# A change to a kernel

A Trainium2 kernel in Tile. Each change is traced through the code before it is run; then its result is given, and at the end why.

## The inputs

From the reference program:

~~~python
D_MODEL = 1024
BATCH = 1
SEQ = 1024
DEPTH = 1
CONV_W = D_MODEL // 2
N_HEADS = 8
HEAD_DIM = (D_MODEL - CONV_W) // N_HEADS
ATTN_W = N_HEADS * HEAD_DIM
IN_COLS = 3 * CONV_W + 3 * ATTN_W
CONV_K = 3
D_FF = 2816
PLE_DIM = 256
DILATED_PAIRS = ((128, 1), (512, 4), (2048, 16))
BLOCK = 128
EPS = 1e-6
CHUNK = 64
Q_BLOCK = 128
HEAD_DIM_2 = 64
MIX_WIDTH = D_MODEL
A_WIDTH = MIX_WIDTH // 2
B_WIDTH = MIX_WIDTH - A_WIDTH
A_HEADS = A_WIDTH // HEAD_DIM_2
B_HEADS = B_WIDTH // HEAD_DIM_2
KV_LATENT = 128
IDX_HEADS = 4
IDX_DIM = 32
TOPK_MAX = 256
NUM_BUCKETS = 32
MAX_DISTANCE = 128
ROPE_BASE = 10000.0
RMS_EPS = 1e-6
GN_EPS = 1e-5
FFN_HIDDEN = ((-(-(8 * D_MODEL) // 3) + 255) // 256) * 256
IN_SIZES = [A_WIDTH, KV_LATENT, IDX_HEADS * IDX_DIM, IDX_DIM, IDX_HEADS,
            B_WIDTH, B_WIDTH, B_WIDTH, B_WIDTH]
IN_WIDTH = sum(IN_SIZES)
IN_OFFSETS = [int(o) for o in np.cumsum(IN_SIZES)[:-1]]
_drawn_inputs = setup_inputs
def setup_inputs(seed=0):
    out = dict(first_inputs(seed))
    for name, value in second_inputs(seed + 1).items():
        if name != "x":
            out[name + "_2"] = value
    return out
def setup_inputs(seed=0):
    import zlib
    import numpy as np
    out = dict(_drawn_inputs(seed))
    spreads = {}
    factors = {'conv_b': 8.0,
     'ffn_conv_b': 8.0,
     'g_ple': 7.038,
     'norm1_w_2': 4.484,
     'q_norm_w_2': 8.0,
     'k_norm_w_2': 8.0,
     'kv_norm_w_2': 8.0,
     'rel_bias_2': 8.0,
     'ret_gn_w_2': 8.0,
     'ret_gn_b_2': 8.0,
     'norm2_w_2': 5.919}
    for name, (base, spread) in spreads.items():
        noise = np.random.default_rng([zlib.crc32(name.encode()), seed]).standard_normal(out[name].shape)
        drawn = base * np.exp(spread * noise) if base else spread * noise
        out[name] = __import__('jax').numpy.asarray(drawn.astype(out[name].dtype))
    for name, factor in factors.items():
        out[name] = (out[name] * factor).astype(out[name].dtype)
    return out
~~~

## The kernel

This version passes the check below. Parts that the changes do not touch are left out, as marked.

~~~python
from contextlib import ExitStack
import concourse.bass as bass
from concourse import mybir
F32 = mybir.dt.float32
F32R = mybir.dt.float32r
I32 = mybir.dt.int32
BF16 = mybir.dt.bfloat16
AF = mybir.ActivationFunctionType
OP = mybir.AluOpType
AX = mybir.AxisListType
PSUM = bass.MemoryType.PSUM
DRAM = bass.MemoryType.DRAM
T = 1024
D = 1024
# ... lines 15 to 17 left out
HALF = (slice(0, 512), slice(512, 1024))
BIG = 1.0e30
class Cycle:
    def __init__(self, items):
        self.items, self.n = items, 0
    def __call__(self):
        self.n += 1
        return self.items[(self.n - 1) % len(self.items)]
class Ctx:
    def __init__(self, tc, ctx, n_units):
        self.tc, self.nc = tc, tc.nc
        self.sb = ctx.enter_context(tc.tile_pool(name="sb", bufs=1))
        self.small = ctx.enter_context(tc.tile_pool(name="small", bufs=4))
        self.ps = ctx.enter_context(tc.tile_pool(name="ps", bufs=1, space=PSUM))
        self.dr = ctx.enter_context(tc.tile_pool(name="dr", bufs=1, space=DRAM))
        self.free_units = [self.sb.ring(4096, name=f"u{i}") for i in range(n_units)]
        self.taken = {}
        self.wraw = [self.take() for _ in range(2)]
        self.whi = [self.take() for _ in range(4)]
        self.wlo = [self.take() for _ in range(4)]
        self.wn, self.early = 0, []
        self.bank = [self.ps.tile([128, 512], F32, name=f"m{i}") for i in range(8)]
        self.ring = Cycle(self.bank)
    def take(self):
        u = self.free_units.pop(0)
        self.n_taken = getattr(self, "n_taken", 0) + 1
# ... lines 44 to 49 stand in the diff
        for u in us:
            if isinstance(u, (list, tuple)):
                self.give(*u)
            else:
                self.free_units.append(self.taken.pop(id(u))[0])
    def slot(self):
        i = self.wn
        self.wn += 1
        return self.wraw[i % 2], self.whi[i % 4], self.wlo[i % 4]
    def load(self, src, cols=1024):
        s = self.slot()
        self.nc.sync.dma_start(s[0][:, :cols], src)
        return s
    def weights(self, src, cols=1024, eng=None):
        raw, hi, lo = self.early.pop(0) if self.early else self.load(src, cols)
        self.split(raw[:, :cols], hi[:, :cols], lo[:, :cols], eng)
        return hi.bitcast(F32R), lo.bitcast(F32R)
    def split(self, x, hi, lo, eng=None):
        self.nc.scalar.activation(hi.bitcast(F32R), x, AF.Copy)
        (eng or self.nc.vector).tensor_tensor(lo.bitcast(F32R), x, hi, OP.subtract)
def mm3(nc, out, w, a, first, last, skip=False):
    nc.tensor.matmul(out, w[0], a[0], start=first, stop=False, skip_group_check=skip)
    nc.tensor.matmul(out, w[0], a[1], start=False, stop=False, skip_group_check=skip)
    nc.tensor.matmul(out, w[1], a[0], start=False, stop=last, skip_group_check=skip)
# ... lines 74 to 79 left out
class Norm:
    def __init__(self, c, nfeat, gain, eps):
        self.c, self.nfeat, self.gain, self.eps = c, nfeat, gain, eps
        self.acc = None
        self.seen = [False, False]
    def add(self, x, h, tmp=None):
        c, s = self.c, HALF[h]
        if not self.seen[h]:
            self.seen[h] = True
            self.acc = c.take() if self.acc is None else self.acc
            c.nc.scalar.activation(self.acc[:, s], x[:, s], AF.Square)
            return
        t = c.take() if tmp is None else tmp
        c.nc.scalar.activation(t[:, s], x[:, s], AF.Square)
        c.nc.vector.tensor_tensor(self.acc[:, s], self.acc[:, s], t[:, s], OP.add)
        if tmp is None:
            c.give(t)
    def rstd(self, hs, ring):
        c = self.c
        nc = c.nc
        p, b = ring(), ring()
        n = 4 * len(hs)
        for j in range(n):
            o = hs[j // 4] * 512 + j % 4 * 128
            nc.tensor.matmul(p[:, j:j + 1], self.acc[:, o:o + 128], c.ones, start=True, stop=True)
        r = rsqrt(c, p[:, 0:n], n, 1.0 / self.nfeat, self.eps)
        for j in range(n):
# ... lines 107 to 112 stand in the diff
        c.nc.vector.scalar_tensor_tensor(t[:, s], x[:, s], self.gain[:, k:k + 1], rb, OP.mult, OP.mult)
        c.split(t[:, s], hi[:, s], lo[:, s], eng)
        c.give(t)
    def apply(self, xs, his, los, h, ring, rb=None):
        c = self.c
        rb = self.rstd((h,), ring)[0] if rb is None else rb
        for k, x in enumerate(xs):
            self.one(x, k, his[k], los[k], h, rb, c.nc.gpsimd if k % 2 else c.nc.vector)
        if h == 1:
            c.give(self.acc)
def pairs(his, los):
    return [(a.bitcast(F32R), b.bitcast(F32R)) for a, b in zip(his, los)]
def cols(p, s):
    return (p[0][:, s], p[1][:, s])
def conv_taps(nc, dst, src, w0, w1, s=slice(0, T)):
    for w, d in ((w1, 1), (w0, 2)):
        o = slice(max(s.start, d), s.stop)
        i = slice(o.start - d, o.stop - d)
        nc.vector.scalar_tensor_tensor(dst[:, o], src[:, i], w, dst[:, o], OP.mult, OP.add)
def ple_load(c, a):
    nc = c.nc
    c.pu, c.pw = c.takes(2), [c.slot() for _ in range(2)]
    src = a["w_ple_proj"].rearrange("u p (k e) -> u p k e", k=2)
    def p(h):
        for k in range(2):
            nc.sync.dma_start(c.pu[k][:, HALF[h]], a["pT"][k][:, HALF[h]])
    def w(u, half):
        nc.sync.dma_start(c.pw[u][0].rearrange("p (k e) -> p k e", k=2)[:, :, half], src[u][:, :, half])
    p(0)
    w(0, slice(0, 256))
    setup(c, a)
    p(1)
    w(0, slice(256, 512))
    c.x0 = c.takes(8)
    for k in range(8):
        nc.sync.dma_start(c.x0[k][:, HALF[0]], a["xT"][k][:, HALF[0]])
    w(1, slice(0, 512))
def ple_proj(c, a, ring):
    nc = c.nc
    ph, pl = c.takes(2), c.takes(2)
    def split_p(h):
        for k in range(2):
            c.split(c.pu[k][:, HALF[h]], ph[k][:, HALF[h]], pl[k][:, HALF[h]])
    def split_w(u, e):
        v = [t.rearrange("p (k e) -> p k e", k=2)[:, :, e] for t in c.pw[u]]
        c.split(*v)
    split_p(0)
    split_w(0, slice(0, 256))
    split_p(1)
    split_w(0, slice(256, 512))
    acts = pairs(ph, pl)
    w0 = c.load(a["w_qkv"][2][0])
# ... lines 165 to 192 left out
def token_major(c, src, acts, ring, evac, n=256, eng=None):
# ... lines 194 to 209 left out
def qkv_group(c, a, g, acts, ring):
# ... lines 211 to 215 left out
    def put(dst, scale, eps):
        def evac(b, q):
            us = units(dst)
            r = head_rms(c, b, 8, scale, eps).rearrange("p (t x h) -> p t x h", x=2, h=2)
            for x in range(2):
                o = us[x][:, q * 256:(q + 1) * 256].rearrange("p (t h d) -> p t h d", t=2, h=2)
                i = b.rearrange("p (t x h d) -> p t x h d", t=2, x=2, h=2)[:, :, x]
                nc.vector.tensor_tensor(o, i, r[:, :, x, :].unsqueeze(3).to_broadcast([128, 2, 2, 64]), OP.mult)
        return evac
# ... lines 225 to 260 left out
def pack_pair(c, src, hp, gain, hi, lo, ring, both=()):
# ... lines 262 to 278 left out
class Attention:
    def __init__(self, c):
        self.c = c
        self.s, self.tr, self.out = Cycle(c.bank[2:5]), Cycle(c.bank[5:7]), Cycle(c.bank[7:8])
        self.st = {}
        self.first = Cycle(c.bank[5:8])
    def logits(self, hp, qi):
# ... lines 286 to 290 left out
        ps = c.takes(2)
        for e, r in enumerate(self.low_rows):
# ... lines 293 to 295 left out
            for c0 in range(0, n, 512):
# ... lines 297 to 300 left out
                lo = r2[:, c0 // 512:c0 // 512 + 1]
# ... lines 302 to 306 left out
    def values(self, hp, qi):
        c, nc = self.c, self.c.nc
        ps = self.st.pop((hp, qi))
# ... lines 310 to 339 left out
    def run(self, filler, rates):
        units = [(h, q) for h in range(4) for q in range(8)]
        pk, due = None, 0.0
        for i in range(len(units) + 1):
            if i < len(units):
                hp, qi = units[i]
                if qi == self.pack_at and hp < 3:
                    pk = self.pack(hp + 1)
                self.logits(hp, qi)
            due += rates[min(i // 8, 3)]
            while due >= 1.0:
                next(filler, None)
                due -= 1.0
            if i:
                self.values(*units[i - 1])
            if pk is not None:
                next(pk, None)
class Attention1(Attention):
    low_rows = ROWS
    def __init__(self, c, a, ring):
        super().__init__(c)
        self.a, self.ring, self.pack_at = a, ring, 3
        self.packs = {}
        self.tabs = {}
        self.norm, self.late = Norm(c, 512, c.vec["g_out_attn"], 1e-6), []
# ... lines 365 to 371 left out
    def operands(self, hp):
        return self.packs[hp]
# ... lines 374 to 383 left out
    def sums(self):
        for y, half in self.late:
            self.norm.add(y, half)
        self.late = None
    def finish(self, hp, half, o, rb):
# ... lines 389 to 396 left out
        else:
            self.late.append((c.ya[hp], half))
        if half:
            c.give(*self.packs[hp], c.v[hp])
def mixer1(c, a, h, xs, proj, norm_x):
    acts = pairs(*h)
    ring = Cycle(c.bank[0:2])
    tabs = c.takes(2)
    c.tab = Cycle(tabs)
    c.q, c.k, c.v, c.ya = {}, {}, {}, {}
    c.yc = [c.dr.tile([128, 1024], F32, name=f"yc{j}") for j in range(4)]
    def fill():
        yield from first
        norm_c = Norm(c, 512, c.vec["g_out_conv"], 1e-6)
        cv = conv_branch(c, a, acts, ring, norm_c)
        g1 = qkv_group(c, a, 1, acts, ring)
# ... lines 413 to 418 left out
        yield from out_conv(c, a, ring, xs, norm_c, at)
        while len(c.ya) < 4:
            yield
        ya.extend(c.ya[i] for i in range(4))
        hi.extend(c.takes(4))
        lo.extend(c.takes(4))
        at.norm.apply(ya, hi, lo, 0, ring)
        yield
        yield from out_part(c, a["w_out"][1], pairs(hi, lo), ring, xs, (0,), norm, ws=ws, store=c.xf)
    norm, ws = Norm(c, D, c.vec["g_ffn"], 1e-6), {}
    ya, hi, lo = [], [], []
    first = qkv_group(c, a, 0, acts, ring)
    for i in range(17):
        next(first)
        if i in (1, 3):
            next(norm_x)
        if i >= 1:
            next(proj, None)
    filler = fill()
    at = Attention1(c, a, ring)
    for _ in at.pack(0):
        next(filler)
    at.run(filler, (2.08, 2.2, 2.5, 2.68))
    c.give(tabs)
    for _ in filler:
        pass
    ops = Operands(c, 4)
    at.norm.apply(ya, hi, lo, 1, c.ring)
    c.give(ya)
    ops.first(norm, xs, norm.rstd((0,), c.ring)[0])
    quads = Quads(c, ops, hidden_pairs(a["w_gate"], a["w_up"]))
# ... lines 450 to 458 stand in the diff
    rb = n.rstd((0, 1), ring)
    c.give(n.acc)
    for j in range(4):
        yc, p, l = c.takes(3)
        hi.append(p)
        lo.append(l)
        nc.sync.dma_start(yc, c.yc[j])
# ... lines 466 to 470 left out
    at.sums()
    yield from out_part(c, a["w_out"][0], pairs(hi, lo), ring, xs, (0, 1), load=a["xT"])
    c.give(hi, lo)
def out_part(c, src, acts, ring, xs, halves, norm=None, load=None, ks=range(4), ws=None, store=None):
    nc = c.nc
    n = len(ks)
    for u in range(4):
        if ws is None:
            w = c.weights(src[u][:, ks[0] * 256:(ks[0] + n) * 256], cols=n * 256)
        else:
            if u not in ws:
                ws[u] = c.weights(src[u])
            w = cols(ws[u], slice(ks[0] * 256, (ks[0] + n) * 256))
        for m in range(2):
            if load is not None:
                xs.append(c.take())
                nc.sync.dma_start(xs[-1], load[2 * u + m])
            for h in halves:
                b, s = ring(), HALF[h]
                for i in range(n):
                    mm3(nc, b, cols(w, slice(i * 256 + m * 128, i * 256 + m * 128 + 128)), cols(acts[ks[i]], s),
# ... lines 492 to 494 left out
                if store is not None:
                    nc.sync.dma_start(store[2 * u + m][:, s], x[:, s])
                if norm is not None:
                    norm.add(x, h)
                yield
ORDER = (1, 2, 6, 7, 5, 4, 3)
LO, HI = slice(0, 512), slice(512, 1024)
class Operands:
    def __init__(self, c, n):
        self.c, self.n = c, n
        self.u = {p: [None] * n for p in ORDER}
    def put(self, p, j, x, eng=None):
        t = self.u[p][j] = self.c.take()
        self.c.split(x, t[:, LO], t[:, HI], eng)
# ... lines 509 to 517 stand in the diff
        c = self.c
        self.gain, self.xs = norm.gain, xs
        self.t = c.takes(self.n)
        for j, t in enumerate(self.t):
# ... lines 522 to 601 stand in the diff
        if p == 2:
            return w0[:, HI]
        if p == 6:
            s = self.s[n] = c.take()
            tt(s[:, LO], w1[:, LO], w1[:, HI], OP.add)
            tt(s[:, HI], s[:, LO], w0[:, LO], OP.subtract)
            return s[:, HI]
        if p == 7:
            tt(w1[:, LO], w0[:, LO], w1[:, LO], OP.subtract)
            return w1[:, LO]
        if p == 5:
            return self.s[n][:, LO]
        if p == 4:
            return w1[:, HI]
        tt(w0[:, HI], w0[:, HI], self.s[n][:, HI], OP.subtract)
        return w0[:, HI]
    def product(self, p, bank, u):
        n = self.acts.n
        for j in range(n):
            w = tuple(u[:, o + j * 128:o + j * 128 + 128].bitcast(F32R) for o in (0, 512))
            mm3(self.c.nc, bank, w, self.acts.parts(p, j), p in (1, 2, 7) and j == 0, j == n - 1,
# ... lines 623 to 639 stand in the diff
        elif p == 5:
            tt(t[1][:, HI], bank, t[1][:, HI], OP.add)
        elif p == 4:
            tt(t[1][:, LO], bank, t[1][:, LO], OP.add)
    def gate(i, g, cc):
        def evac(p, bank):
            collect(g, p, bank)
            if conv:
                if p == 3:
                    nc.scalar.activation(g[0][:, HI], bank, AF.Copy)
                if p in (4, 3):
                    e = 1 if p == 4 else 0
                    f = 2 * i + e
                    cw, cb = conv
                    y = c.take()
# ... lines 655 to 659 left out
                    cc[e] = y
            else:
                if p == 2:
                    nc.scalar.activation(g[0][:, LO], g[0][:, LO], AF.Silu)
                    cc[0] = g[0]
                elif p == 4:
                    nc.scalar.activation(g[1], g[1], AF.Silu)
                    cc[1] = g[1]
                elif p == 3:
                    nc.scalar.activation(g[0][:, HI], bank, AF.Silu)
        return evac
    def up(i, u, cc):
# ... lines 672 to 678 stand in the diff
            if p == 4:
                tt(u[1], u[1], cc[1], OP.mult)
                nc.sync.dma_start(hd[i][:, 512:1024], u[1][:, LO])
                nc.sync.dma_start(hd[i][:, 3072:3584], u[1][:, HI])
                c.give(cc[1])
            elif p == 3:
                tt(u[0][:, HI], bank, cc[0][:, HI], OP.mult)
                c.give(cc[0])
                d, e = c.takes(2)
                tt(e[:, LO], u[0][:, HI], u[0][:, LO], OP.subtract)
                tt(d[:, LO], u[1][:, HI], e[:, LO], OP.subtract)
                tt(d[:, HI], u[1][:, HI], u[0][:, HI], OP.subtract)
                nc.sync.dma_start(hd[i][:, 1024:2048], d)
                tt(e[:, HI], u[1][:, LO], d[:, LO], OP.subtract)
                nc.sync.dma_start(hd[i][:, 2048:3072], e)
                c.give(d, e, u)
        return evac
    jobs = []
# ... lines 697 to 822 stand in the diff
            b = c.ring()
            for k in range(NK):
                mm3(nc, b, cols(w, slice(k * 128, k * 128 + 128)), cols(acts[k], s), k == 0, k == NK - 1)
            nc.scalar.activation(sg[:, s], b, AF.Sigmoid)
            nc.gpsimd.tensor_tensor(sg[:, s], sg[:, s], pp[:, s], OP.mult)
            nc.vector.tensor_tensor(xs[m][:, s], xs[m][:, s], sg[:, s], OP.add)
            c.give(pp, sg)
            nc.sync.dma_start(c.xd[m][:, s], xs[m][:, s])
            norm.add(xs[m], hh)
        norm.apply(xs, *h, hh, c.ring)
    return h
def block1(c, a):
    proj = ple_proj(c, a, Cycle(c.bank[2:5]))
    h = []
# ... lines 837 to 846 stand in the diff
    n = Norm(c, D, gain, 1e-6)
    for k in range(8):
        n.add(xs[k], 0)
        if k % 2:
            next(filler, None)
    rb, = n.rstd((0,), Cycle(c.bank[6:8]))
    next(filler, None)
    his, los = c.takes(8), c.takes(8)
    h += his, los
    n.apply(xs, his, los, 0, c.ring, rb)
# ... lines 857 to 859 left out
    ring = Cycle([c.bank[6], c.bank[5]])
    rb, = n.rstd((1,), ring)
    yield
    n.apply(xs, his, los, 1, ring, rb)
    c.give(xs)
    yield
class TopK:
    BY_DVE, BY_ACT = (7, 4, 2), (6, 5, 3)
    NONE = -3.0e38
    def __init__(self, c, ikp, iqp, iw):
        self.c, self.ikp, self.iqp, self.iw = c, ikp, iqp, iw
        u = c.takes(5)
        self.units = u
        self.s = {7: u[0], 6: u[1][:, 0:896], 5: u[2][:, 0:768], 4: u[3][:, 0:640], 2: u[3][:, 640:1024],
                  3: u[4][:, 0:512], 0: u[4][:, 512:640], 1: u[4][:, 640:896]}
        self.m0 = c.takes(2)
        self.bank = Cycle(c.bank[4:8])
    def last(self, i):
        w = 256 if i else 128
        o = (i % 4) * 256 + 256 - w
        return self.m0[i // 4][:, o:o + w]
    def run(self):
        c, nc = self.c, self.c.nc
        for i in (0, 1):
            n = 128 * (i + 1)
            m = self.last(i)
            nc.gpsimd.memset(m, 0.0)
            nc.gpsimd.memset(m[0:64, n - 64:n], BIG)
        for i in self.BY_DVE + self.BY_ACT:
            yield from self.score(i)
        c.give(self.index_units)
        yield from self.bisect()
        for i in (2, 3, 4, 5, 6, 7):
            yield from self.mask(i)
# ... lines 894 to 919 left out
        self.T, self.cg = t[:, 24:30], t[:, 30:36]
# ... lines 921 to 969 left out
    def mask(self, i):
        c, nc = self.c, self.c.nc
        j = (self.BY_DVE + self.BY_ACT).index(i)
        tau, need = self.T[:, j:j + 1], self.cg[:, j:j + 1]
# ... lines 974 to 984 left out
class Latent:
    def __init__(self, c):
        self.c = c
        self.ck, self.iq = c.takes(2)
        self.ikwu = c.take()
        self.ikw = self.ikwu[:, 0:288].rearrange("p (t e) -> p t e", t=8)
    def product(self, a, acts, ring):
        c, nc = self.c, self.c.nc
        w = [c.weights(a["w2_latent"][i, :, :(3, 3, 2)[i] * 292], cols=(3, 3, 2)[i] * 292) for i in range(3)]
        for t in range(8):
            b = ring()[:, 0:292]
            tok = slice(t * 128, t * 128 + 128)
            for k in range(NK):
                wk = cols(w[k // 3], slice((k % 3) * 292, (k % 3 + 1) * 292))
                ah, al = cols(acts[k], tok)
                nc.tensor.matmul(b, ah, wk[0], start=k == 0, stop=False)
                nc.tensor.matmul(b, ah, wk[1], start=False, stop=False)
                nc.tensor.matmul(b, al, wk[0], start=False, stop=k == NK - 1)
            nc.scalar.activation(self.ck[:, tok], b[:, 0:128], AF.Copy)
            nc.vector.tensor_copy(self.iq[:, tok], b[:, 128:256])
            nc.vector.tensor_copy(self.ikw[:, t], b[:, 256:292])
            yield
    def index(self, ring):
# ... lines 1008 to 1022 left out
        for u in range(3):
            x = c.take()
            for t in range(2):
                i = 2 + 2 * u + t
                xv = x[:, t * 512:(t + 1) * 512].rearrange("p (h s e d) -> p h s e d", h=4, s=2, e=2)
                src = self.iq[:, i * 128:(i + 1) * 128].rearrange("p (h d) -> p h d", h=4).unsqueeze(2) \
# ... lines 1029 to 1045 left out
    def keys(self, a, ring):
# ... lines 1047 to 1065 left out
        for h in range(2):
# ... lines 1067 to 1074 left out
            s4 = sq[:, 0:256].rearrange("p (t d) -> p t d", t=4)
# ... lines 1076 to 1095 left out
class Retention:
    def __init__(self, c, a, g):
        self.c, self.a, self.g = c, a, g
        self.qkv = c.dr.tile([8, 128, 768], F32, name=f"qkv{g}")
    def put(self, i, t0, src):
        dst = self.qkv[t0:t0 + 2, :, 256 * i:256 * i + 256].rearrange("t p e -> p t e")
        self.c.nc.sync.dma_start(dst, src.rearrange("p (t e) -> p t e", t=2))
# ... lines 1103 to 1130 left out
    def run(self, ring, yd):
# ... lines 1132 to 1137 left out
        def operands(t):
            x, tr = c.takes(2)
            nc.sync.dma_start(x[:, 0:768], self.qkv[t])
            q, k, v = (x[:, 256 * i:256 * i + 256] for i in range(3))
            b = ring()
            for p in range(2):
                pr = slice(p * 128, p * 128 + 128)
                nc.tensor.transpose(b[:, pr], q[:, pr], c.ident)
                nc.tensor.transpose(b[:, 256 + p * 128:384 + p * 128], k[:, pr], c.ident)
            nc.scalar.activation(tr[:, 0:512], b, AF.Copy)
            if t:
                nc.gpsimd.tensor_tensor(tr[:, 512:768], tr[:, 0:256], gq, OP.mult)
            if t < 7:
                nc.gpsimd.tensor_tensor(k, k, gk, OP.mult)
            return x, tr
# ... lines 1153 to 1168 left out
        for t in range(8):
# ... lines 1170 to 1203 left out
            if t < 7:
# ... lines 1205 to 1208 left out
                for p in range(2):
                    for e in range(2):
                        r = tops[e]
                        ps = sb[r, p * 128 + e * 64:p * 128 + e * 64 + 64]
# ... lines 1213 to 1218 left out
            s4 = st[0].rearrange("p (h d) -> p h d", h=4)
# ... lines 1220 to 1231 left out
class Attention2(Attention):
    low_rows = (slice(0, 128), slice(0, 128))
    def __init__(self, c, lat, ring):
        super().__init__(c)
        self.lat, self.ring, self.pack_at = lat, ring, 5
        self.packs, self.hi, self.lo = {}, [], []
# ... lines 1238 to 1241 left out
    def operands(self, hp):
        return self.packs[hp], (self.lat.kh, self.lat.kh), self.lat.kl
# ... lines 1244 to 1269 left out
    flip, rb = oh[:, 512:640], oh[:, 640:1024]
# ... lines 1271 to 1293 left out
def mix(*streams):
    total = max(n for _, n in streams)
    done = [0] * len(streams)
# ... lines 1297 to 1307 left out
def block2(c, a, h, out):
    nc = c.nc
    acts = pairs(*h)
    ring, side, six = Cycle(c.bank[0:2]), Cycle(c.bank[2:4]), Cycle(c.bank[2:8])
# ... lines 1312 to 1337 left out
        for hh in range(2):
# ... lines 1339 to 1359 left out
    hi, lo, xs = [], [], []
    def fill():
        yield from queries(1)
        c.give(*h)
        for j in range(4):
            t, p, l = c.takes(3)
            nc.sync.dma_start(t, yd[j])
            c.split(t, p, l)
            hi.append(p)
            lo.append(l)
            c.give(t)
        yield from out_part(c, a["w_out_2"][1], pairs(hi, lo), ring, xs, (0, 1), load=c.xd)
        c.give(hi, lo)
        yield from out_part(c, a["w_out_2"][0], pairs(at.hi[0:2], at.lo[0:2]), ring, xs, (0,), ks=(0, 1))
        while len(at.hi) < 4:
            yield
        yield from out_part(c, a["w_out_2"][0], pairs(at.hi, at.lo), ring, xs, (0,), norm, ks=(2, 3), ws=ws, store=c.xf)
        rb.extend(norm.rstd((0,), ring))
    p0, latent, first = r0.products(acts, ring), lat.product(a, acts, ring), first_gate()
    for _ in chain((latent, 4), (first, 1), (latent, 4), (first, 2)):
# ... lines 1380 to 1382 left out
    tk = lat.tk.run()
    for _ in mix((p0, 19), (tk, 23), (keys, 4), (t5_tables(c, a, side), 3)):
        pass
    for _ in mix((r1.products(acts, ring), 24), (tk, 11), (r0.run(six, yd), 34)):
# ... lines 1387 to 1389 left out
    for _ in mix((chain((queries(0), 8), (gated, 2)), 10), (tk, 10), (r1.run(six, yd), 34)):
        pass
    c.give(c.decay, c.gtab)
    c.t5 = c.takes(2)
    for u in range(2):
        nc.sync.dma_start(c.t5[u], c.t5d[u])
    at = Attention2(c, lat, ring)
    for _ in mix((at.pack(0), 2), (gated, 4), (tk, 4)):
        pass
    at.masks = tk
    norm, ws, rb = Norm(c, D, c.vec["norm2_w_2"], 1e-6), {}, []
    filler = fill()
    at.run(filler, (1.57, 1.3, 1.17, 1.38))
    for _ in filler:
        pass
    c.give(lat.kh, lat.kl, lat.v, lat.tk.units, lat.tk.m0, c.t5)
    ops = Operands(c, 4)
    ops.first(norm, xs, rb[0])
    quads = Quads(c, ops, hidden_pairs(a["w_gate_2"], a["w_up_2"]))
# ... lines 1409 to 1417 stand in the diff
        ("ret_gn_b_2", 4), ("norm2_w_2", 8), ("gchunk", 4)]
def setup(c, a):
    nc = c.nc
    c.ident = c.sb.tile([128, 128], F32, name="ident")
    nc.sync.dma_start(c.ident, a["ident"])
    c.den = c.sb.tile([128, 64], F32, name="den")
    c.state = c.sb.tile([128, 2, 64], F32, name="state")
    c.yss = c.sb.tile([128, 64], F32, name="yss")
    nv = sum(n for _, n in VECS)
    vt = c.sb.tile([128, nv], F32, name="vecs")
    nc.sync.dma_start(vt, a["vecs"])
    c.vec, o = {}, 0
    for name, n in VECS:
        c.vec[name] = vt[:, o:o + n]
# ... lines 1432 to 1437 left out
    nc.vector.tensor_scalar(c.qg, c.vec["q_norm_g"], -1.0, None, OP.mult)
    c.qg2 = c.sb.tile([128, 1], F32, name="qg2")
    nc.vector.tensor_scalar(c.qg2, c.vec["q_norm_w_2"], -1.0, None, OP.mult)
    c.gchunk = c.vec["gchunk"]
def body(tc, a, out):
    with ExitStack() as ctx:
        c = Ctx(tc, ctx, 51)
        ple_load(c, a)
        c.xd = [c.dr.tile([128, 1024], F32, name=f"xd{m}") for m in range(8)]
        c.xf = [c.dr.tile([128, 1024], F32, name=f"xf{m}") for m in range(8)]
        block2(c, a, block1(c, a), out)
def tiles_fm(w, width=128):
    import numpy as np
    K, M = w.shape
    return np.ascontiguousarray(w.reshape(K // 128, 128, M // width, width).transpose(2, 1, 0, 3)).reshape(
        M // width, 128, K // 128 * width)
def fcols(v, n=None):
    import numpy as np
    return np.ascontiguousarray(v.reshape(-1, 128).T)
def prep(i):
    import numpy as np
    i = {k: np.asarray(v) for k, v in i.items()}
    o = {}
    o["xT"] = np.ascontiguousarray(i["x"][0].T).reshape(8, 128, 1024)
    o["pT"] = np.ascontiguousarray(i["p"][0, 0].T).reshape(2, 128, 1024)
# ... lines 1463 to 1478 left out
    v.update({"norm1_w_2": fcols(i["norm1_w_2"][0]), "q_norm_w_2": np.tile(i["q_norm_w_2"][0], 2)[:, None],
              "k_norm_w_2": np.tile(i["k_norm_w_2"][0], 2)[:, None], "kv_norm_w_2": fcols(i["kv_norm_w_2"][0]),
              "ret_gn_w_2": fcols(i["ret_gn_w_2"][0]), "ret_gn_b_2": fcols(i["ret_gn_b_2"][0]),
              "norm2_w_2": fcols(i["norm2_w_2"][0])})
# ... lines 1483 to 1571 left out
~~~

## The check

Each version is built for the chip and then run in the instruction-level simulator with its race detector on. The run must end, and the outputs must be finite and agree with the reference within bounds. A version can fail by a data race, a semaphore race, a deadlock, NaN or inf, wrong values, a read of memory that it has not written, or a refusal by the build. The simulator fills memory that was never written with NaN and refuses most reads of bytes that still belong to an earlier tile. Tile gives a tile its slot at its first write; tiles of one tag take their slots in the order in which the code first writes them, while other ready work may be reordered; a deadlock over slots is found when the kernel is built. The race detector takes semaphore waits and drains, with what follows from them, as order. Queue order serves between TensorE's matmuls and transposes, except in the row-tile case below; on another engine it does not order a compute instruction's write after an earlier compute instruction's read, whatever the distance. It also counts as data races, when nothing orders them, two engines on one PSUM bank and 32-partition quadrant, reads included; two matmuls from different row tiles of one tiling mode into one bank and quadrant; and two Pool instructions in which different Q7 cores both read or both write the same 16 partitions, the cores being counted from each operand's start partition. A wait on an engine's compute instruction covers its earlier compute instructions. Most reads of SBUF or PSUM bytes last written under another tensor's name are refused, padding included.

## Change 1, to the kernel above

~~~diff
--- before.py
+++ after.py
@@ -44,6 +44,9 @@
         t = u.tile([128, 1024], F32, name=f"t{self.n_taken}")
         self.taken[id(t)] = (u, t)
         return t
+    def take_last(self):
+        self.free_units.insert(0, self.free_units.pop())
+        return self.take()
     def takes(self, n):
         return [self.take() for _ in range(n)]
     def give(self, *us):
@@ -107,6 +110,10 @@
             nc.tensor.transpose((b, p)[j // 4][:, j % 4 * 128:j % 4 * 128 + 128],
                                 r[:, j:j + 1].to_broadcast([128, 128]), c.ident)
         return (b, p)[:len(hs)]
+    def last(self, ring):
+        rb, = self.rstd((1,), ring)
+        self.c.give(self.acc)
+        return rb
     def one(self, x, k, hi, lo, h, rb, eng):
         c, s = self.c, HALF[h]
         t = c.take()
@@ -450,9 +457,7 @@
     for _ in out_part(c, a["w_out"][1], pairs(hi, lo), c.ring, xs, (1,), norm, ws=ws, store=c.xf):
         pass
     c.give(hi, lo)
-    rb = norm.rstd((1,), c.ring)[0]
-    c.give(norm.acc)
-    return quads, rb
+    return quads, norm.last
 def out_conv(c, a, ring, xs, n, at):
     nc = c.nc
     hi, lo = [], []
@@ -509,9 +514,6 @@
     def parts(self, p, j):
         t = self.u[p][j]
         return t[:, LO].bitcast(F32R), t[:, HI].bitcast(F32R)
-    def give(self):
-        for ts in self.u.values():
-            self.c.give(ts)
     def scaled(self, out, x, k, rb):
         self.c.nc.vector.scalar_tensor_tensor(out, x, self.gain[:, k:k + 1], rb, OP.mult, OP.mult)
     def first(self, norm, xs, rb):
@@ -522,80 +524,90 @@
             for k, p, s in ((j, 1, LO), (j + self.n, 2, HI)):
                 self.scaled(t[:, s], xs[k][:, LO], k, rb)
                 self.put(p, j, t[:, s], c.nc.gpsimd)
-    def second(self, rb):
+    def second(self, rb, then):
         c = self.c
         tt = c.nc.vector.tensor_tensor
         self.t2 = c.takes(self.n)
-        for j, (t, v) in enumerate(zip(self.t, self.t2)):
+        for j, v in enumerate(self.t2):
             for k, s in ((j, LO), (j + self.n, HI)):
                 self.scaled(v[:, s], self.xs[k][:, HI], k, rb)
                 c.give(self.xs[k])
+            then(j)
+        for j, (t, v) in enumerate(zip(self.t, self.t2)):
             tt(t[:, LO], v[:, LO], t[:, LO], OP.subtract)
             d = c.take()
             tt(d[:, LO], v[:, HI], t[:, LO], OP.subtract)
             tt(t[:, HI], t[:, HI], d[:, LO], OP.subtract)
-            self.put(6, j, d[:, LO], c.nc.gpsimd if j % 2 == 0 else None)
+            self.put(6, j, d[:, LO])
             c.give(d)
     def rest(self, p):
         c = self.c
         for j, (t, v) in enumerate(zip(self.t, self.t2)):
             if p == 7:
                 c.nc.vector.tensor_tensor(v[:, LO], v[:, HI], v[:, LO], OP.subtract)
-                self.put(7, j, v[:, LO], c.nc.gpsimd)
+                self.put(7, j, v[:, LO])
             elif p == 5:
-                self.put(5, j, t[:, LO], c.nc.gpsimd if j % 2 else None)
+                self.put(5, j, t[:, LO])
             else:
                 x = t if p == 4 else v
-                self.put(p, j, x[:, HI], c.nc.gpsimd if j % 2 else None)
+                self.put(p, j, x[:, HI])
                 c.give(x)
 class Quads:
-    GROUP = 3
+    GROUP = 4
     def __init__(self, c, acts, srcs):
         self.c, self.acts, self.srcs = c, acts, srcs
         self.ring = [t for p in zip(c.whi, c.wlo) for t in p]
         c.give(c.wraw)
         g = range(self.GROUP)
-        self.steps = [(n, p) for ps in ((1, 2), (6,), (7,)) for n in g for p in ps]
-        self.steps += [(n, p) for n in g for p in (5, 4, 3)]
+        self.steps = [(n, p) for ps in ((1, 2), (6,)) for n in g for p in ps]
+        self.steps += [(n, p) for i in g[::2] for p in (7, 5, 4, 3) for n in (i, i + 1)]
         self.steps += [(n, p) for n in range(self.GROUP, len(srcs)) for p in ORDER]
         self.raw, self.s, self.ops, self.done = {}, {}, [], 0
         for n in g:
-            self.load(n)
-    def load(self, n):
+            self.load(n, 0, c.take())
+    def load(self, n, i, t):
+        self.raw.setdefault(n, []).append(t)
+        self.c.nc.sync.dma_start(t, self.srcs[n][i])
+    def loads(self, n):
         if n < len(self.srcs):
-            self.raw[n] = self.c.takes(2)
-            for t, src in zip(self.raw[n], self.srcs[n]):
-                self.c.nc.sync.dma_start(t, src)
+            for i in range(2):
+                self.load(n, i, self.c.take())
     def prep(self, upto):
         while self.done < min(len(self.steps), upto):
             n, p = self.steps[self.done]
-            if (n, p) == (0, 5):
-                self.load(self.GROUP)
+            if (n, p) == (3, 3):
+                self.loads(self.GROUP)
             elif p == 1 and n >= self.GROUP:
-                self.load(n + 1)
+                self.loads(n + 1)
             u = self.ring[self.done % 8]
             self.c.split(self.operand(n, p), u[:, LO], u[:, HI])
             if p == 3:
                 self.c.give(self.raw.pop(n), self.s.pop(n))
             self.ops.append(u)
             self.done += 1
-    def run(self, jobs, rb):
-        c = self.c
-        self.prep(2 * self.GROUP)
-        self.acts.second(rb)
-        late, banks = [7, 5, 4, 3], {}
+    def run(self, jobs, rstd, last):
+        c, g = self.c, self.GROUP
+        self.prep(2 * g)
+        late, banks = {2 * g + 1: 7, 3 * g: 5, 3 * g + 2: 4, 3 * g + 4: 3}, {}
         for i, (n, p) in enumerate(self.steps):
-            self.prep(i + 8)
-            if late and n == 0 and p in (6, 7, 5, 4):
-                self.acts.rest(late.pop(0))
+            if i == 2 * g:
+                self.acts.second(rstd(Cycle([banks[0][1], banks[1][1]])),
+                                 lambda j: self.load(j, 1, c.take_last()))
+            if i >= 2 * g:
+                self.prep(i + 8)
+            if i in late:
+                self.acts.rest(late[i])
             if n not in banks:
                 banks[n] = c.ring(), c.ring()
             bank = banks[n][0 if p in (1, 6, 5, 3) else 1]
             self.product(p, bank, self.ops.pop(0))
+            if n == len(jobs) - 1:
+                c.give(self.acts.u.pop(p))
+                last(p, self)
             jobs[n](p, bank)
-        c.wraw = c.takes(2)
     def operand(self, n, p):
-        c, (w0, w1) = self.c, self.raw[n]
+        c, (w0, *rest) = self.c, self.raw[n]
+        w1 = rest[0] if rest else None
         tt = c.nc.vector.tensor_tensor
         if p == 1:
             return w0[:, LO]
@@ -623,17 +635,18 @@
                 skip=p not in (1, 2, 7))
 def hidden_pairs(w_gate, w_up):
     return [(w[2 * i], w[2 * i + 1]) for i in range(NFF // 2) for w in (w_gate, w_up)]
-def ffn(c, quads, rb, w_down, xd, norm, conv=None, out=None):
+def ffn(c, quads, rstd, w_down, xd, norm, conv=None, out=None):
     nc = c.nc
     tt = nc.vector.tensor_tensor
     hd = c.dr.tile([11, 128, 3584], F32, name="hd" + ("2" if out is not None else ""))
     def collect(t, p, bank):
         if p == 1:
-            t += c.takes(2)
+            t.append(c.take())
             nc.scalar.activation(t[0][:, LO], bank, AF.Copy)
         elif p == 2:
             tt(t[0][:, LO], bank, t[0][:, LO], OP.add)
         elif p == 6:
+            t.append(c.take())
             nc.scalar.activation(t[1][:, LO], bank, AF.Copy)
         elif p == 7:
             nc.scalar.activation(t[1][:, HI], bank, AF.Copy)
@@ -672,7 +685,7 @@
         first = []
         def evac(p, bank):
             collect(u, p, bank)
-            if 0 in cc and p in (2, 4) and not first:
+            if 0 in cc and p in (2, 4, 3) and not first:
                 first.append(p)
                 tt(u[0][:, LO], u[0][:, LO], cc[0][:, LO], OP.mult)
                 nc.sync.dma_start(hd[i][:, 0:512], u[0][:, LO])
@@ -697,126 +710,145 @@
     for i in range(11):
         cc = {}
         jobs += gate(i, [], cc), up(i, [], cc)
-    quads.run(jobs, rb)
-    quads.acts.give()
-    return down(c, hd, w_down, xd, norm, out)
-def down(c, hd, w_down, xd, norm, out):
-    nc = c.nc
-    tt = nc.vector.tensor_tensor
-    n = 11
-    a, b = c.bank[0:4], c.bank[4:8]
-    xs, s4, kept = {}, [], {}
-    def raw(src, width=1024):
-        t = c.take()
-        nc.sync.dma_start(t[:, :width], src)
+    second = Down(c, hd, w_down, xd, norm, out)
+    quads.run(jobs, rstd, second.ahead)
+    return second.run()
+class Down:
+    N = 11
+    def __init__(self, c, hd, w_down, xd, norm, out):
+        self.c, self.hd, self.w, self.xd, self.norm, self.out = c, hd, w_down, xd, norm, out
+        self.a, self.b = c.bank[0:4], c.bank[4:8]
+        self.seq = [(s, j) for s in range(len(STAGES)) for j in range(self.N)]
+        self.xs, self.s4, self.kept, self.x, self.v, self.loaded = {}, [], {}, {}, {}, 0
+    def dma(self, t, src):
+        self.c.nc.sync.dma_start(t, src)
         return t
-    def loads(stage, j):
-        o = sum(len(s) for s in STAGES[:stage]) * 512
-        x = raw(hd[j][:, o:o + 512 * len(STAGES[stage])], 512 * len(STAGES[stage]))
+    def ahead(self, p, quads):
+        c = self.c
+        if p == 1:
+            self.ring_x = Cycle(c.takes(6))
+            self.load(2)
+        elif p == 6:
+            self.load(3)
+            o = quads.done % 8
+            self.ring = Cycle(c.takes(4) + quads.ring[o:] + quads.ring[:o])
+    def load(self, upto):
+        c = self.c
+        while self.loaded < min(upto, len(self.seq)):
+            stage, j = self.seq[self.loaded]
+            need = 2 if stage in (1, 2) else 1
+            if len(self.x) + len(self.v) + need > len(self.ring_x.items):
+                return
+            self.loaded += 1
+            o = sum(len(s) for s in STAGES[:stage]) * 512
+            width = 512 * len(STAGES[stage])
+            if stage == 0:
+                self.kept[j] = self.dma(c.take(), self.w[j][0])
+            elif stage < 3:
+                self.v[stage, j] = self.dma(self.ring_x(), self.w[j][1])
+            x = self.ring_x()
+            self.dma(x[:, :width], self.hd[j][:, o:o + width])
+            self.x[stage, j] = x[:, :width]
+    def parts(self, x):
+        h, l = self.ring(), self.ring()
+        n = x.shape[1]
+        self.c.split(x, h[:, :n], l[:, :n])
+        return h, l
+    def operands(self, stage, j):
+        c = self.c
+        tt = c.nc.vector.tensor_tensor
+        x, v = self.x.pop((stage, j)), self.v.pop((stage, j), None)
         if stage == 0:
-            kept[j] = raw(w_down[j][0])
-            return x, None
-        return x, raw(w_down[j][1]) if stage < 3 else None
-    def load_x(m, halves):
-        xs[m] = xs.get(m) or c.take()
-        nc.sync.dma_start(xs[m][:, halves], xd[m][:, halves])
-    early = [loads(0, j) for j in range(2)]
-    extra = c.takes(4)
-    ring = Cycle(extra + [t for p in zip(c.whi, c.wlo) for t in p])
-    def parts(x, width):
-        h, l = ring(), ring()
-        c.split(x[:, :width], h[:, :width], l[:, :width])
-        return h, l
-    def operands(stage, j):
-        x, w = early.pop(0) if early else loads(stage, j)
-        width = 512 * len(STAGES[stage])
-        if stage == 0:
-            r = parts(kept[j], width), parts(x, width)
-        elif stage == 1:
+            return self.parts(self.kept[j]), self.parts(x)
+        if stage == 1:
             if j % 2 == 0:
-                s4.append(c.take())
-            u, v, w = kept.pop(j), w, c.take()
+                self.s4.append(c.take())
+            u, w = self.kept.pop(j), c.take()
             tt(w[:, LO], v[:, LO], v[:, HI], OP.add)
             tt(w[:, LO], w[:, LO], u[:, LO], OP.subtract)
             tt(w[:, HI], u[:, LO], v[:, LO], OP.subtract)
-            tt(s4[j // 2][:, HALF[j % 2]], u[:, HI], w[:, LO], OP.subtract)
-            c.give(u, v)
-            r = parts(w, width), parts(x, width)
+            tt(self.s4[j // 2][:, HALF[j % 2]], u[:, HI], w[:, LO], OP.subtract)
+            r = self.parts(w), self.parts(x)
             c.give(w)
-        elif stage == 2:
-            tt(w[:, LO], w[:, LO], w[:, HI], OP.add)
-            r = parts(w, width), parts(x, width)
-            c.give(w)
+            if j < 4:
+                self.xs[2 * j + 1] = self.dma(u, self.xd[2 * j + 1])
+            else:
+                c.give(u)
+            return r
+        if stage == 2:
+            tt(v[:, LO], v[:, LO], v[:, HI], OP.add)
+            return self.parts(v), self.parts(x)
+        return self.parts(self.s4[j // 2][:, HALF[j % 2]]), self.parts(x)
+    def product(self, j, i, m, p, ops):
+        w, x = ops
+        bank = (self.b if p in (2, 7, 4) else self.a)[m]
+        lo = slice(i * 512 + m * 128, i * 512 + m * 128 + 128)
+        mm3(self.c.nc, bank, [t[:, lo].bitcast(F32R) for t in w], [t[:, HALF[i]].bitcast(F32R) for t in x],
+            p in (1, 2, 7) and j == 0, j == self.N - 1, skip=p not in (1, 2, 7))
+    def add(self, t, h, bank, done=True):
+        nc, x = self.c.nc, self.xs[t][:, HALF[h]]
+        nc.vector.tensor_tensor(x, bank, x, OP.add)
+        if done:
+            if self.norm is not None:
+                self.norm.add(self.xs[t], h)
+            else:
+                nc.sync.dma_start(self.out[t][:, HALF[h]], x)
+    def sums(self, stage):
+        if stage == 0:
+            order = [(2 * m, 0, self.a[m], False) for m in range(4)] + [(2 * m, 0, self.b[m], True) for m in range(4)]
+        elif stage == 1:
+            order = [(2 * m + 1, h, b[m], False) for h, b in ((0, self.a), (1, self.b)) for m in range(4)]
         else:
-            r = parts(s4[j // 2][:, HALF[j % 2]], width), parts(x, width)
-        c.give(x)
-        return r
-    def product(j, i, m, p, ops, last=False):
-        w, x = ops
-        bank = (b if p in (2, 7, 4) else a)[m]
-        lo = slice(i * 512 + m * 128, i * 512 + m * 128 + 128)
-        mm3(nc, bank, [t[:, lo].bitcast(F32R) for t in w], [t[:, HALF[i]].bitcast(F32R) for t in x],
-            p in (1, 2, 7) and j == 0, j == n - 1, skip=p not in (1, 2, 7))
-    def add(t, h, bank, done=True):
-        x = xs[t][:, HALF[h]]
-        tt(x, bank, x, OP.add)
-        if done:
-            if norm is not None:
-                norm.add(xs[t], h)
+            order = [(2 * m + 1, h, b[m], True) for h, b in ((1, self.a), (0, self.b)) for m in range(4)]
+        for o in order:
+            self.add(*o)
+    def run(self):
+        c, n = self.c, self.N
+        extra = self.ring.items[:4]
+        for stage, ps in enumerate(STAGES):
+            tail = []
+            for j in range(n):
+                at = stage * n + j
+                self.load(at + 6)
+                ops = self.operands(stage, j)
+                if stage == 3 and j >= n - 3:
+                    tail.append((j, ops))
+                    continue
+                for i, p in enumerate(ps):
+                    for m in range(4):
+                        self.product(j, i, m, p, ops)
+                if stage == 0 and j in (4, 5, 6, 7):
+                    t = 2 * (j - 4)
+                    self.xs[t] = c.take()
+                    self.dma(self.xs[t][:, LO], self.xd[t][:, LO])
+                elif stage == 2 and j in (4, 5, 6, 7):
+                    t = 2 * (j - 4)
+                    self.dma(self.xs[t][:, HI], self.xd[t][:, HI])
+                elif stage == 3 and j == 3 and self.norm is not None:
+                    xl = [self.xs[m] for m in range(8)]
+                    nh, nl = c.takes(8), c.takes(8)
+                    self.norm.apply(xl, nh, nl, 0, Cycle(self.b))
+            if stage < 3:
+                self.sums(stage)
             else:
-                nc.sync.dma_start(out[t][:, HALF[h]], x)
-    for stage, ps in enumerate(STAGES):
-        tail = []
-        for j in range(n):
-            ops = operands(stage, j)
-            if stage == 3 and j >= n - 3:
-                tail.append((j, ops))
-                continue
-            for i, p in enumerate(ps):
                 for m in range(4):
-                    product(j, i, m, p, ops)
-            if stage == 0 and j in (4, 5, 6, 7):
-                load_x(2 * (j - 4), HALF[0])
-            if stage == 1 and j in (4, 5, 6, 7):
-                load_x(2 * (j - 4) + 1, slice(0, T))
-            if stage == 2 and j in (4, 5, 6, 7):
-                load_x(2 * (j - 4), HALF[1])
-        if stage == 0:
-            for m in range(4):
-                add(2 * m, 0, a[m], False)
-            for m in range(4):
-                add(2 * m, 0, b[m])
-        elif stage == 1:
-            for m in range(4):
-                add(2 * m + 1, 0, a[m], False)
-            for m in range(4):
-                add(2 * m + 1, 1, b[m], False)
-        elif stage == 2:
-            for m in range(4):
-                add(2 * m + 1, 1, a[m])
-            for m in range(4):
-                add(2 * m + 1, 0, b[m])
-            if norm is not None:
-                nh, nl = c.takes(8), c.takes(8)
-                xl = [xs[m] for m in range(8)]
-                norm.apply(xl, nh, nl, 0, Cycle(b))
-        else:
-            for m in range(4):
-                for j, ops in tail:
-                    product(j, 0, m, 3, ops)
-                add(2 * m, 1, a[m])
-    c.give(extra, s4)
-    if norm is None:
-        return None
-    norm.apply(xl, nh, nl, 1, Cycle(b))
-    return xl, (nh, nl)
+                    for j, ops in tail:
+                        self.product(j, 0, m, 3, ops)
+                    self.add(2 * m, 1, self.a[m])
+        c.give(extra, self.s4, self.ring_x.items)
+        c.wraw = c.takes(2)
+        if self.norm is None:
+            return None
+        return xl, (nh, nl), lambda: self.norm.apply(xl, nh, nl, 1, Cycle(self.b))
 STAGES = ((1, 2), (6, 7), (5, 4), (3,))
-def ple(c, a, xs, h, norm):
+def ple(c, a, xs, h, norm, second):
     nc = c.nc
     acts = pairs(*h)
     for hh in range(2):
         s = HALF[hh]
         for m in range(8):
+            if (hh, m) == (0, 2):
+                second()
             w = c.weights(a["w_ple_gate"][m])
             pp, sg = c.takes(2)
             nc.sync.dma_start(pp[:, s], c.pp[m][:, s])
@@ -837,10 +869,10 @@
     norm = norm_in(c, h, c.x0, c.vec["g_mix"], proj)
     next(norm)
     xs = []
-    quads, rb = mixer1(c, a, h, xs, proj, norm)
-    xs, h = ffn(c, quads, rb, a["w_down"], c.xf, Norm(c, D, c.vec["g_ple"], 1e-6),
+    quads, rstd = mixer1(c, a, h, xs, proj, norm)
+    xs, h, second = ffn(c, quads, rstd, a["w_down"], c.xf, Norm(c, D, c.vec["g_ple"], 1e-6),
                 conv=(c.vec["ffn_conv_w"], c.vec["ffn_conv_b"]))
-    h = ple(c, a, xs, h, Norm(c, D, c.vec["norm1_w_2"], 1e-6))
+    h = ple(c, a, xs, h, Norm(c, D, c.vec["norm1_w_2"], 1e-6), second)
     c.give(xs)
     return h
 def norm_in(c, h, xs, gain, filler):
@@ -1409,9 +1441,7 @@
     for _ in out_part(c, a["w_out_2"][0], pairs(at.hi, at.lo), c.ring, xs, (1,), norm, ws=ws, store=c.xf):
         pass
     c.give(at.hi, at.lo)
-    rb = norm.rstd((1,), c.ring)[0]
-    c.give(norm.acc)
-    ffn(c, quads, rb, a["w_down_2"], c.xf, None, out=out)
+    ffn(c, quads, norm.last, a["w_down_2"], c.xf, None, out=out)
 VECS = [("g_mix", 8), ("conv_w", 12), ("conv_b", 4), ("q_norm_g", 1), ("k_norm_g", 1), ("g_out_conv", 4),
         ("g_out_attn", 4), ("g_ffn", 8), ("ffn_conv_w", 66), ("ffn_conv_b", 22), ("g_ple", 8),
         ("norm1_w_2", 8), ("q_norm_w_2", 1), ("k_norm_w_2", 1), ("kv_norm_w_2", 1), ("ret_gn_w_2", 4),
~~~

### Trace

1. Hunks in order.
- `take_last` rotates the newest freed unit to the front.
- `Norm.last` does `rstd((1,), ring)` and gives `acc`. `mixer1` and `block2` hand over that method instead of `rb`.
- `Operands.second` gets a callback. The Pool splits in `second` and `rest` become Vector splits.
- `Quads`: `GROUP` 4, new step order, second raw halves loaded late, `rstd` put in banks of the group.
- `collect` takes its second tile at p 6, and `up` also tests p 3.
- `down` becomes class `Down`: a ring of 6 input units, early loads, `xs` odd tiles reusing `kept` units.
- The second half's `apply` moves into `ple` at (0, 2).

2. Step list with g = 4. Indices 0-7 are (0,1),(0,2)...(3,2), and 8-11 are p 6 for n 0-3. Then 12,13 = (0,7),(1,7); 14,15 p 5; 16,17 p 4; 18,19 p 3; 20-27 repeat this for n 2, 3. That is 28 = 4 x 7, and 18 x 7 more gives 154. `late` is {9:7, 12:5, 14:4, 16:3}. The first products needing those parts are at 12, 14, 16 and 18, so each part is put in time. Part 6 comes from `second` at i = 8.

3. Weight ring of 8. `prep(8)` fills slots 0-7 and products 0-7 pop them with no prep. At i = 8, `prep(16)` rewrites slots 0-7 after all eight products were written. At i = 9, step 16 goes to slot 0, used by product 8. At i = 146, step 153 goes to slot 1, used by step 145. No slot is overwritten ahead of its product.

4. Does `operand` see a missing `w1`? Steps 0-7 need only `w0`. Step 8 (p 6) reads `w1`, prepared after `second`, whose `then(j)` runs for j 0-3 and calls `self.load(j, 1, ...)`. `self.n` is 4 and GROUP is 4, so all four are appended. n = 4 is loaded at prep of (3,3), n = 5 at (4,1); at n = 21, `loads(22)` is stopped by `n < len(self.srcs)`.

5. Do the `rstd` banks hold live sums? `banks[0][1]` and `banks[1][1]` held P2, evacuated by the jobs at steps 1 and 3. Their next product is p 7, which starts a new group (`p in (1, 2, 7) and j == 0`); the PSUM page says such a start clears the bits of the whole bank. The live P1 sums are in index-0 banks, which are distinct because four pairs use eight consecutive banks of the 8-cycle. `rb` in `banks[1][1]` is read by eight `scaled` calls before product (1,7) at 13. `scaled` has one PSUM input and one SBUF input on Vector, which is legal.

6. `take_last` in `then(j)`: `c.give(self.xs[k])` has just appended xs[j+4], whose HI half was read by the preceding `scaled`. LO was read in `first`, the norm and the store earlier. The new DMA waits only on earlier instructions. No cycle arises.

7. Unit count, 51 in all. At the start of `run`: whi/wlo 8, xs 8, t 4, parts 1 and 2 8, raw 4, acc 1 = 33. Steps 0-7 add 4 job tiles: 37. At i = 8: acc back 36, t2 40, xs swapped for 4 raws 36, part 6 40 (41 with `d`), four `s` 44, job tile 45. At i = 9: rest(7) 49, job tile 50. At i = 10: 51. At i = 11 another job tile would make 52, so would `free_units.pop(0)` fail on an empty list? `prep(19)` runs first and prepares step 18 = (0,3), which gives raw (2) and `s` (1): 48, then 49.

8. Continuing: i = 12 gives three more (46), rest(5) makes 50. rest(4) at 14 and rest(3) at 16 touch 51 and return to 50, since each put is followed by `c.give(x)`. At 16 the conv gate takes `y`: 51. `up` at 17 gives `cc[1]`. At 18 another `y` is taken. At 19 prep of (2,3) gives three before `d, e`. The lines between `y` and `cc[e] = y` are left out; whether they take another unit is not shown. The printed takes fit exactly.

9. Jobs in the interleaved order. `up` (1,4) at 17 needs `cc[1]`, set by gate (0,4) at 16. With conv, `cc[0]` appears only at 18, after up's p 4; the added 3 in `p in (2, 4, 3)` performs the LO multiply and store at 19, before `e` subtracts `u[0][:, LO]`. Without conv, `cc[0]` exists after step 1, so p 2 does it. `t[1]` is first written at p 6, its first use.

10. End of the quads. For n = 21, `c.give(self.acts.u.pop(p))` follows the last product of that part. p 1 takes 6 + 2 units and reads hd[0], hd[1], already stored by jobs 0-3. At p 6 `done` = 154, `o` = 2, so the ring begins with four new units and then slot 2, the oldest. `operands` writes that ring only after all products are written.

11. `ring_x`: entries enter as v, x and leave in `operands` in the same order, with their reads written at once. The guard keeps at most six outstanding, so the cycle never reaches an unread tile. When item `at` is missing nothing is outstanding and the guard admits it. The tail in stage 3 holds 3 x 4 = 12 parts, exactly the ring length.

12. `Down` sums. `xs` even LO loads come in stage 0, HI in stage 2. Odd tiles are loaded into `u` after its last `tt` in stage 1, j 0-3, under the same tile name. The `sums` orders match the former ones. At stage 3, j 3, all LO halves have been squared, and `b` banks are idle since p 3 uses `a`. Units there: 8 + 6 + 4 + 6 + 8 + 1 + 16 = 49, plus one temporary, 50.

13. Delayed `apply`. Before (0, 2), `ple` reads only half 0 of `h` and writes only `xs[m]` LO; `apply` reads HI and writes HI of nh/nl. hh = 1 comes later. `c.wraw` is retaken in `Down.run` before `c.weights`. Banks 4-7 shared with `c.ring` have each `ple` sum evacuated within its own iteration, and `rb` readers precede later products in the code.

14. Weighing: no printed line yields a fault. The tightest place is the 51 of 51 units at i = 10, closed by the `self.c.give(self.raw.pop(n), self.s.pop(n))` of step 18 at i = 11. The riskiest new access is `rstd` in two group banks, closed by the start at p 7. Remaining doubt is a unit held in left-out lines, which would stop the build. A pass is expected.

Verdict before the run: it passes the check (chance of passing: 82 in 100).

### Result

The version passed the check.

## Why change 1 passed

A near version produced NaN or inf:

~~~text
NonfiniteError: hd_4704 has 65536 nan elements, 50%
~~~

From that version to this one:

~~~diff
--- before.py
+++ after.py
@@ -686,5 +686,5 @@
         def evac(p, bank):
             collect(u, p, bank)
-            if 0 in cc and p in (2, 4) and not first:
+            if 0 in cc and p in (2, 4, 3) and not first:
                 first.append(p)
                 tt(u[0][:, LO], u[0][:, LO], cc[0][:, LO], OP.mult)
~~~

The easiest thing to break was the first half-block store of the hidden rows. With conv, `cc[0]` is set only by the gate's p 3.

In the old order gate 0 ran 5, 4, 3 before up 1 reached p 4, so `p in (2, 4)` sufficed. The new order `for p in (7, 5, 4, 3) for n in (i, i + 1)` puts up (1,4) at step 17, before gate (0,3) at 18. Only up (1,3) at 19 then finds `0 in cc`. The added 3 makes it multiply `u[0][:, LO]` and store `hd[i][:, 0:512]`, before `tt(e[:, LO], u[0][:, HI], u[0][:, LO], OP.subtract)`. Jobs 2 and 3 behave alike. From n = 4 on, the gate finishes first and p 2 fires.

The near version omits that 3, so the store never happens for `hd[0]` and `hd[1]`. Stage 0 reads 128 x 1024 elements of `hd[j]`, and columns 0 to 511 are unwritten: 128 x 512 = 65536, 50%, as in the message. The NaN fill of unwritten memory is the checker's rule. That the store is missing comes from the code.

The units also fit: by the printed takes they reach 51 of 51 at i = 10, and the prep of (0,3) frees three at i = 11.

On a chip. No chip run of this version is shown, and a pass in the simulator leaves that open.

The trace in hindsight. The forecast was right. Step 9 decided it: it placed `cc[0]` at 18 and the multiply and store at 19, which is exactly what the near version lacks. Step 14 ranked `rstd` in two group banks as the riskiest access, although the near failure lay in step 9. Step 8 rested on left-out lines between `y` and `cc[e] = y`; the pass settles that the build finds room there, and that the bank reuse of step 5 and the ring reuse of steps 10 and 11 satisfy the checker.

To carry over. When a change interleaves jobs that share a dictionary such as `cc`, list at which step each key is set and at which steps the consumer tests for it, and confirm that some tested step still comes later, in the conv and the plain path alike.
